# A change to a kernel

A Trainium2 kernel in raw Bass. Each change is traced through the code before it is run; then its result is given, and at the end why.

## The inputs

From the reference program:

~~~python
D_MODEL = 1024
BATCH = 1
SEQ = 256
DEPTH = 2
DEC_BATCH = 1
DEC_SEQ = 512
PAST_LEN = 128
GRID_W = 64
HEAD_DIM = 64
BRANCH_WIDTH = 256
N_BRANCHES = 4
NA_HEADS = 4
NA_KH_MAX = 8
NA_KW = 16
NA_QBLK_W = 16
NA_KBLK_W = NA_QBLK_W + NA_KW
ML_HEADS = 4
ML_CHUNK = 64
ML_N_GATES = 4
CONV_WIDTH = 31
ATT_Q_HEADS = 4
ATT_KV_HEADS = 2
ATT_GROUP = ATT_Q_HEADS // ATT_KV_HEADS
ATT_QBLK = 128
ROPE_THETA = 10000.0
ROPE_AXIS_DIM = HEAD_DIM // 2
MOE_GROUPS = 4
MOE_EXPERTS_PER_GROUP = 4
MOE_N_EXPERTS = MOE_GROUPS * MOE_EXPERTS_PER_GROUP
MOE_TOP_K = 2
MOE_D_EXPERT = 256
NORM_EPS = 1e-6
NEG_INF = -1e30
F32 = jnp.float32
NA_COLS = 3 * NA_HEADS * HEAD_DIM
ML_COLS = 4 * ML_HEADS * HEAD_DIM + ML_N_GATES * ML_HEADS
CONV_COLS = 2 * BRANCH_WIDTH
ATT_COLS = (ATT_Q_HEADS + 2 * ATT_KV_HEADS) * HEAD_DIM
IN_COLS = NA_COLS + ML_COLS + CONV_COLS + ATT_COLS
kernel_name = 'hybrid_bidir_encoder_na_mlstm_conv_gqa_hmoe'
~~~

The reference program's inputs, by name, type and shape:

~~~text
x_prompt: float32 [1, 256, 1024]
x_sample: float32 [1, 512, 1024]
norm_mix_g: float32 [2, 1024]
w_in: float32 [2, 1024, 2832]
na_rpb: float32 [2, 4, 15, 31]
ml_gate_b: float32 [2, 4, 4]
ml_norm_g: float32 [2, 256]
conv_dw_w: float32 [2, 31, 256]
conv_dw_b: float32 [2, 256]
conv_norm_g: float32 [2, 256]
conv_norm_b: float32 [2, 256]
att_q_norm_g: float32 [2, 64]
att_k_norm_g: float32 [2, 64]
w_branch: float32 [2, 4, 256, 1024]
w_gate: float32 [2, 1024, 4096]
b_gate: float32 [2, 4096]
w_out: float32 [2, 1024, 1024]
norm_ffn_g: float32 [2, 1024]
moe_w_group: float32 [2, 1024, 4]
moe_b_group: float32 [2, 4]
moe_w_expert: float32 [2, 1024, 4, 4]
moe_b_expert: float32 [2, 4, 4]
moe_w1: float32 [2, 16, 1024, 256]
moe_w3: float32 [2, 16, 1024, 256]
moe_w2: float32 [2, 16, 256, 1024]
final_norm_g: float32 [1024]
~~~

## The kernel

This version passes the check below. Parts that the changes do not touch are left out, as marked.

~~~python
from contextlib import ExitStack
import numpy as np
import concourse.bass as bass
from concourse import mybir
F32 = mybir.dt.float32
ALU = mybir.AluOpType
ACT = mybir.ActivationFunctionType
AX = mybir.AxisListType
P = 128
D = 1024
KD = D // P
L = 2
GROUPS = [(0, 2), (2, 4)]
T = sum(n for _, n in GROUPS)
TOK = T * P
HALF = TOK // 2
# ... lines 17 to 19 left out
HEADS = 4
TAPS = 31
PAD = TAPS // 2
NBR = 4
# ... lines 24 to 35 left out
CW = KD * 512
# ... lines 37 to 40 left out
SEGS = [(0, 256, 0), (256, 512, 256 + PAD)]
# ... lines 42 to 59 left out
def tile_group(tile):
    return 0 if tile < GROUPS[0][1] else 1
PROJ_UNITS = {"at": 6, "nv": 6, "mo": 6, "mg": 2}
PAIRED = ("cv", "gate", "ml", "na")
GATE_PAIRS = KD * NBR // 2
PRODUCTS = 7
CHUNK_NAMES = ["at", "cv", "gate0", "gate1", "gate2", "ml", "na", "mo", "nv", "gate3", "gate4", "gate5", "gate6",
               "gate7", "out0", "out1"]
def chunk_of(name, u, r=0):
    return CHUNK_NAMES.index("mo" if name == "mg" else f"gate{u // 2}" if name == "gate" else name)
def schedule():
    steps, count, at = [], {}, {}
    def add(kind, *key):
        i = count.get(kind, 0)
        count[kind] = i + 1
        at[(kind, *key)] = i
        steps.append((kind, i, key))
    def proj(name):
        for u in range(PROJ_UNITS[name]):
            add("proj", name, u)
    paired = [("cv", 0), ("cv", 1)] + [("gate", g) for g in range(6)] + [("ml", 0), ("ml", 1), ("na", 0), ("na", 1)]
    paired += [("gate", g) for g in range(6, GATE_PAIRS)]
    def product(name, g, r):
        add("proj", name, g, r)
        q = paired.index((name, g))
        if r == 2 and q + 1 < len(paired) and chunk_of(*paired[q + 1]) <= chunk_of(name, g) + 1:
            add("prep", *paired[q + 1])
    gates_left = iter([(g, r) for g in range(GATE_PAIRS) for r in range(PRODUCTS)])
    def gate(n, conv=False):
        for _ in range(n):
            product("gate", *next(gates_left))
            if conv:
                add("conv")
    def attention(name, fill, conv=False, late=()):
        late = list(late)
        pairs = [(name, tile, hp) for tile in range(T) for hp in range(HEADS // 2)]
        for i, u in enumerate(pairs):
            gate(fill(i), conv)
            if late:
                add("turn", *late.pop(0))
            add("ptrans", *u)
            if i + 1 < len(pairs):
                add("score", *pairs[i + 1])
                add("exp", *pairs[i + 1])
            if conv:
                add("conv")
            if i + 1 < len(pairs):
                add("norm", *pairs[i + 1])
            gate(2, conv)
            add("attend", *u)
    def first_scores(name):
        for kind in ("score", "exp", "norm"):
            add(kind, name, 0, 0)
    add("prep", "cv", 0)
    for u in range(PROJ_UNITS["at"]):
        add("proj", "at", u)
    add("rope", 1, 0)
    for i in range(2 * PRODUCTS):
        product("cv", i // PRODUCTS, i % PRODUCTS)
        if i in (1, 5):
            add("rope", 1, 1 + i // 5)
        if i in (3, 5, 7, 9, 11, 13):
            add("turn", "qk", (i - 3) // 2)
    add("glu")
    first_scores("at")
    attention("at", lambda i: 2 - i % 2, conv=True)
    for i in range(2 * PRODUCTS):
        product("ml", i // PRODUCTS, i % PRODUCTS)
        if 1 <= i <= T:
            add("turn", "cy", i - 1)
    for i in range(2 * PRODUCTS):
        product("na", i // PRODUCTS, i % PRODUCTS)
    add("cnorm")
    for u in range(PROJ_UNITS["mo"]):
        add("proj", "mo", u)
        if u == 4:
            add("ctanh")
    for u in range(PROJ_UNITS["mg"]):
        add("proj", "mg", u)
        add("turn", "cv", 2 * u)
        add("turn", "cv", 2 * u + 1)
    add("gates")
    add("bias")
    for u in range(PROJ_UNITS["nv"]):
        add("proj", "nv", u)
        if u == 0:
            add("turn", "cv", 4)
            add("turn", "cv", 5)
        if u == 3:
            add("mofold")
            first_scores("na")
    add("prep", "gate", 6)
    attention("na", lambda i: 1, late=[("am", t) for t in range(T)])
    pairs = [(g, hp) for hp in range(HEADS // 2) for g in range(len(GROUPS))]
# ... lines 154 to 161 stand in the diff
        for j in range(GROUPS[g][1]):
# ... lines 163 to 171 stand in the diff
                add("turn", "ml", j - 1)
        for s in range(2):
            add("ml", g, hp, s)
        add("msq", g, hp)
        gate(1)
    gate(1)
    add("mnorm", *pairs[-1])
    for n, after in ((1, (2, 3)), (1, (4, 5)), (1, ())):
        gate(n)
        for t in after:
            add("turn", "ml", t)
    assert next(gates_left, None) is None
    return steps, at, paired
def program(nc, x_prompt, x_sample, wd, wb, we, wr, pp_in, rows_in, gain_in, bias_in, ffn_in, consts_in, gate_dram, blocks, x_dram, y_prompt, y_sample):
    steps, at, paired = schedule()
    groups = {key: q for q, key in enumerate(paired)}
    units_of = {}
    for kind, i, key in steps:
        units_of[kind] = i + 1
    last_proj = {}
    for kind, i, key in steps:
        if kind == "proj":
            last_proj[chunk_of(*key)] = i
    tt, ts_, stt = nc.vector.tensor_tensor, nc.vector.tensor_scalar, nc.vector.scalar_tensor_tensor
    reduce_, scan, activate = nc.vector.tensor_reduce, nc.vector.tensor_tensor_scan, nc.scalar.activation
    ctx = ExitStack()
    with ctx:
        def sb(name, shape):
            return ctx.enter_context(nc.sbuf_tensor(name, shape, F32))
        def once(name):
            return ctx.enter_context(nc.semaphore(name))
        layer_sems = []
        def sem(name):
            s = ctx.enter_context(nc.semaphore(name))
            layer_sems.append(s.num)
            return s
        x = sb("x", [P, T, D])
        hT = sb("hT", [P, KD, TOK])
        ring = sb("ring", [P, 2, CW])
        wide = sb("wide", [P, CW])
        reg_a = sb("reg_a", [P, 4608])
        reg_b = sb("reg_b", [P, 6200])
        oT = sb("oT", [P, 8, TOK])
        cvx = sb("cvx", [P, 2, CONV_IN])
        consts = sb("consts", [P, C_N])
        rows = sb("rows", [P, R_N])
        pp = sb("pp", [P, PP_N])
        prob = sb("prob", [P, 2, 512])
        probT = sb("probT", [P, 2, 512])
        am_rows = sb("am_rows", [P, TOK])
        dg = sb("dg", [P, 2, 512])
        ones = sb("ones", [P, 4])
        gbuf = sb("gbuf", [P, 2, TOK])
        sums = sb("sums", [P, 2, HALF])
        small = sb("small", [P, 1024])
        slots = ctx.enter_context(nc.sbuf_tensor("slots", [P, T * TOP], mybir.dt.uint32))
        table_e = ctx.enter_context(nc.sbuf_tensor("table_e", [P, SPARE + 2], mybir.dt.int32))
        table_b = ctx.enter_context(nc.sbuf_tensor("table_b", [P, SPARE + 1], mybir.dt.int32))
        wr_sb = am_rows[:, 0:KD * (NG + NE)]
        ident = consts[:, C_ID:C_ID + P]
        cos = consts[:, C_COS:C_COS + 384].rearrange("p (t d) -> p t d", t=T)
        sin = consts[:, C_SIN:C_SIN + 384].rearrange("p (t d) -> p t d", t=T)
        win = consts[:, C_WIN:C_WIN + GRID]
        tri = consts[:, C_TRI:C_TRI + 256].rearrange("p (d t) -> p d t", d=2)
        iota = consts[:, C_IOTA:C_IOTA + SPARE]
        first_row = consts[:, C_ROW:C_ROW + NE]
        back_16 = consts[:, C_BACK:C_BACK + NE]
        before = consts[:, C_BEFORE:C_BEFORE + P]
        cvag = reg_a[:, 0:4 * TOK].rearrange("p (j t) -> p j t", j=4)
        cvy = reg_a[:, 0:2 * CONV_OUT].rearrange("p (j t) -> p j t", j=2)
        cvz = reg_a[:, 3072:4608].rearrange("p (t c) -> p t c", t=T)
        naqk = reg_a[:, 0:4 * TOK].rearrange("p (j t) -> p j t", j=4)
        nav = reg_a[:, 3072:4608].rearrange("p (t c) -> p t c", t=T)
        hm = reg_a[:, 0:1536].rearrange("p (t c) -> p t c", t=T)
        atr = reg_b[:, 0:3072].rearrange("p (t c) -> p t c", t=T)
        att = reg_b[:, 3072:5376].rearrange("p (j t) -> p j t", j=3)
        mlqk = reg_b[:, 0:3072].rearrange("p (j t) -> p j t", j=4)
        mlv = reg_b[:, 3072:4632].rearrange("p (t h c) -> p t h c", t=T, h=HEADS)
        mlv_flat = reg_b[:, 3072:4632 + P]
        mlo = reg_b[:, 4632:6168].rearrange("p (t c) -> p t c", t=T)
# ... lines 252 to 262 left out
        def t2_of(name, g):
            return (cvx[:, 0, 0:512] if name == "gate" and g >= 6 else dg[:, 1, :]).rearrange("p (k n) -> p k n", k=4)
        def out_of(name, g, n, hf):
            half = slice(hf * HALF, (hf + 1) * HALF)
            if name == "gate":
                return gbuf[:, (g + n) % 2, half]
            return {"cv": cvag, "na": naqk, "ml": mlqk}[name][:, 2 * g + n, half]
        def scale_of(name, g):
            return 0.5 if (name, g) == ("cv", 0) else HD ** -0.5 if (name, g) in (("na", 0), ("ml", 1)) else 1.0
        bias_tab = wide[:, :].rearrange("p (h r c) -> p h r c", h=HEADS, r=16)
        def mlw(g, s, d, j, lo, hi):
            n = GROUPS[g][1]
# ... lines 275 to 284 left out
        am = small[:, 200:248].rearrange("p (t d h) -> p t d h", t=T, d=2)
# ... lines 286 to 291 left out
        bank = [ctx.enter_context(nc.psum_tensor(f"bank{i}", [P, 512], F32)) for i in range(8)]
# ... lines 293 to 307 left out
        decay_mm, mlpv_mm = sem("decay_mm"), sem("mlpv_mm")
        a_mix, turn_ev, exp_done, pt_ev = sem("a_mix"), sem("turn_ev"), sem("exp_done"), sem("pt_ev")
# ... lines 310 to 319 left out
        lsig_min, rows_done, masked, mlh_done, mn_done = (sem("lsig_min"), sem("rows_done"), sem("masked"),
# ... lines 321 to 443 left out
        def rope(dve, done, part, piece):
# ... lines 445 to 453 left out
            elif piece == 1:
# ... lines 455 to 556 left out
        def turn_bank(name, t):
            return bank[2 + t % 2] if name in ("ml", "cv") else bank[3]
# ... lines 559 to 564 left out
        def mix_tensor(pe, layer):
# ... lines 566 to 596 left out
            def score(i, name, tile, hp):
                first, n = GROUPS[tile_group(tile)]
                tq, tk = slice(tile * P, (tile + 1) * P), slice(first * P, (first + n) * P)
                score_bank(pe, 2 * i + 1)
                if name == "at":
                    pe.wait_ge(turn_ev, at[("turn", "qk", first + n - 1)] + 1)
# ... lines 603 to 611 left out
            def ptrans(i, name, tile, hp):
                n = GROUPS[tile_group(tile)][1]
# ... lines 614 to 620 left out
            def attend(i, name, tile, hp):
                first, n = GROUPS[tile_group(tile)]
# ... lines 623 to 627 left out
                for k in range(n):
                    for s in range(2):
                        v = (atr[:, first + k, 384 + HD * s:384 + HD * (s + 1)] if name == "at"
                             else nav[:, first + k, P * hp + HD * s:P * hp + HD * (s + 1)])
# ... lines 632 to 634 left out
            def turn(i, name, t):
                if name in ("ml", "cv") and t >= 1:
                    pe.wait_ge(turn_ev, i - 1)
                elif i >= 1:
# ... lines 639 to 642 left out
                elif name == "cy":
                    pe.wait_ge(conv_done, 1)
                    first, _, off = SEGS[tile_group(t)]
                    o = off + t * P - first
                    parts = [cvy[:, j, o:o + P] for j in range(2)]
                elif name == "am":
                    pe.wait_ge(rows_done, 1)
                    parts = [am_rows[:, t * P:(t + 1) * P]]
                else:
# ... lines 652 to 654 left out
                    else:
                        pe.wait_ge(mn_done, 3 if t < GROUPS[0][1] else 4)
                        if t == 0:
                            pe.wait_ge(decay_done, 2 * units_of["decay"])
# ... lines 659 to 663 left out
            def decay(i, g, hp, s):
                first, n = GROUPS[g]
                h = 2 * hp + s
                pe.wait_ge(rows_done, 1)
                if i:
                    pe.wait_ge(decay_done, 2 * i)
                else:
                    pe.wait_ge(pt_ev, 2 * units_of["ptrans"])
                    pe.wait_ge(turn_ev, at[("turn", "am", T - 1)] + 1)
                for d in range(2):
                    own = slice(32 * d, 32 * d + 32)
                    nc.tensor.matmul(bank[2 + d][:, 0:n * P], ident[own, 32 * d + h:32 * d + h + 1].to_broadcast([32, P]),
                                     top_rows[own, first * P:(first + n) * P], start=True, stop=True).then_inc(decay_mm, 1)
            def mls(i, g, hp, j):
                first, n = GROUPS[g]
                tk = slice(first * P, (first + n) * P)
                evicted(pe, at[("proj", "mg", 1)])
                if j == 0 and at[("ml", g, hp, 0)]:
                    pe.wait_ge(mlh_done, at[("ml", g, hp, 0)])
                score_bank(pe, 2 * units_of["score"] + 2 * i + 1)
                for s in range(2):
                    part = slice(HD * s, HD * s + HD)
                    nc.tensor.matmul(bank[4 + s][:, 0:n * P], mlqk[part, 2 + hp, (first + j) * P:(first + j + 1) * P],
                                     mlqk[part, hp, tk], start=True, stop=True).then_inc(score_mm, 1)
            def ml(i, g, hp, s):
                first, n = GROUPS[g]
                pe.wait_ge(score_free, ATT_UNITS + 2 * (at[("mls", g, hp, n - 1)] + 1))
                if i == 0:
                    pe.wait_ge(head_done, units_of["attend"])
                elif s == 0:
                    pe.wait_ge(mlh_done, i - 1)
                for d in range(2):
                    for t in range(n):
                        js = range(t + 1) if d == 0 else range(t, n)
                        for j in js:
                            o = (first + j) * HEADS * (HD + 1) + (2 * hp + s) * (HD + 1)
# ... lines 700 to 702 left out
            for kind, i, key in steps:
                if key[:1] == ("at",) and kind == "proj":
                    continue
                if kind == "proj" and key[0] in PAIRED:
                    product(i, *key)
                elif kind in ("proj", "score", "ptrans", "attend", "turn", "decay", "mls", "ml"):
                    {"proj": proj, "score": score, "ptrans": ptrans, "attend": attend, "turn": turn,
                     "decay": decay, "mls": mls, "ml": ml}[kind](i, *key)
        def mix_scalar(act):
            done = Tally(act, a_mix)
            act.wait_ge(bgh_done, 1)
            at_over = at[("attend", "at", T - 1, HEADS // 2 - 1)] + 1
# ... lines 715 to 717 left out
            def proj(i, name, u):
# ... lines 719 to 723 left out
                if name == "mg":
                    ins = activate(top_rows[:, half], b[:, 0:HALF], ACT.Identity, bias=pp[:, PP_GB:PP_GB + 1])
                elif name == "mo":
                    ins = activate(mlo[:, u, :], b[:, 0:BW], ACT.Tanh, scale=0.5)
                else:
                    done(activate(nav[:, u, :], b[:, 0:BW], ACT.Copy))
                    done(activate(mlv[:, u, :, HD], ones[:, 0:HEADS], ACT.Copy))
                    ins = activate(mlv[:, u, :, 0:HD], b[:, BW:2 * BW].rearrange("p (h c) -> p h c", h=HEADS), ACT.Copy)
                out(ins, i)
            def product(i, name, g, r):
                b, scale = bank[i % 2][:, 0:HALF], scale_of(name, g)
                if r in (0, 2, 3):
                    act.wait_ge(proj_mm, i + 1)
                    out(activate(sums[:, r // 2 if r < 3 else 0, :], b, ACT.Copy, scale=scale), i)
                if name != "gate" and (name, g) != ("cv", 1):
                    if r == 6:
                        act.wait_ge(proj_mm, i + 1)
                        out(activate(out_of(name, g, 0, 1), b, ACT.Copy, scale=scale), i)
                    return
                half = lambda n: bg_half[:, 2 * g + n:2 * g + n + 1] if name == "gate" else 0.0
                def tanh(n, hf):
                    evicted(act, i - 1)
                    c = out_of(name, g, n, hf)
                    done(activate(c, c, ACT.Tanh, scale=0.5, bias=half(n)), cv_tanh if name == "cv" else None)
                def store(n):
                    if name == "cv":
                        return
                    slot = (g + n) % 2
                    act.dma_start(gate_dram[2 * g + n], gbuf[:, slot, :]).then_inc(gate_out[slot], 16)
                if r == 2:
                    tanh(0, 0)
                if r == 5:
                    tanh(1, 1)
                if r == 6:
                    tanh(1, 0)
                    store(1)
                    act.wait_ge(proj_mm, i + 1)
                    out(activate(out_of(name, g, 0, 1), b, ACT.Tanh, scale=0.5, bias=half(0)), i)
                    store(0)
            def exp(i, name, tile, hp):
                S = GROUPS[tile_group(tile)][1] * P
                for s in range(2):
                    act.wait_ge(max_done, 2 * i + s + 1)
                    if i >= 1:
                        act.wait_ge(pt_mm, 2 * i + s - 1)
                    src = bank[4 + s][:, 0:S] if name == "at" else prob[:, s, 0:S]
                    done(activate(prob[:, s, 0:S], src, ACT.Exp, bias=negm[:, s:s + 1],
                                  accum_out=rsum[:, s:s + 1]), exp_done)
            def ptrans(i, name, tile, hp):
                S = GROUPS[tile_group(tile)][1] * P
                for s in range(2):
                    act.wait_ge(pt_mm, 2 * i + s + 1)
                    if i >= 1:
                        act.wait_ge(pv_mm, i)
                    done(activate(probT[:, s, 0:S], pt_bank[s][:, 0:S], ACT.Copy), pt_ev)
            def turn(i, name, t):
                act.wait_ge(turn_mm, i + 1)
                tok = slice(t * P, (t + 1) * P)
                two = turn_bank(name, t)[:, 0:2 * P].rearrange("p (j c) -> p j c", j=2)
                if name == "qk":
                    done(activate(att[:, 0:2, tok], two, ACT.Copy, scale=HD ** -0.5))
                    ins = activate(att[:, 2, tok], bank[3][:, 2 * P:3 * P], ACT.Copy)
                elif name == "cy":
                    ins = activate(cvz[:, t, :], bank[3][:, 0:BW], ACT.Copy)
                elif name == "am":
                    q = bank[3][:, 0:P].rearrange("p (q r) -> p q r", q=4)
                    done(activate(am[:, t, :, :], q[:, 0:2, 0:HEADS], ACT.Copy))
                    ins = activate(em[:, t, :, :], q[:, 2:4, 0:HEADS], ACT.Exp, scale=-1.0)
                else:
                    n = {"ml": 1, "cv": 2}[name]
                    ins = activate(oT[:, 2 * n:2 * n + 2, tok], two, ACT.Copy, scale=0.5)
                done(ins, turn_ev)
            def gates():
                act.wait_ge(lsig_min, 1)
                r = sum_rows[0:64, :]
                done(activate(r, top_rows[64:128, :], ACT.Abs))
                done(activate(r, r, ACT.Exp, scale=-1.0))
                done(activate(r, r, ACT.Ln, bias=1.0), lsig_ln)
            def dexp(i2, g, hp, s, d):
                first, n = GROUPS[g]
                S = n * P
                i = i2 // 2
                if i == 0:
                    act.wait_ge(score_free, ATT_UNITS)
# ... lines 808 to 819 stand in the diff
            def ctanh(i):
                act.wait_ge(cz_done, 1)
                done(activate(cvt, cvz, ACT.Tanh, scale=0.5), ctanh_done)
            for kind, i, key in steps:
                if key[:1] == ("at",) and kind == "proj":
                    continue
                if kind == "gates":
                    gates()
                elif kind == "proj" and key[0] in PAIRED:
                    product(i, *key)
                elif kind in ("proj", "exp", "ptrans", "turn", "dexp", "ctanh"):
                    {"proj": proj, "exp": exp, "ptrans": ptrans, "turn": turn, "dexp": dexp,
                     "ctanh": ctanh}[kind](i, *key)
        def mix_vector(dve, layer):
            done = Tally(dve, v_mix)
            at_over = at[("attend", "at", T - 1, HEADS // 2 - 1)] + 1
            if layer:
                dve.wait_ge(x_saved, 16 * T)
            dve.wait_ge(ht_ev, 2 * T)
            done(tt(s_of[0], quarter[1][0], quarter[1][1], ALU.add), s_done)
            done(tt(s_of[1], s_of[0], quarter[0][0], ALU.subtract), s_done)
            done(tt(s_of[2], quarter[0][0], quarter[1][0], ALU.subtract), s_done)
            done(tt(s_of[3], quarter[0][1], s_of[1], ALU.subtract), s_done)
            h4 = lambda a: a.rearrange("p t (h d) -> p t h d", d=HD)
            row = lambda o, n: rows[:, o:o + n].unsqueeze(1).to_broadcast([P, T, n])
            def product(i, name, g, r):
                b, scale = bank[i % 2][:, 0:HALF], scale_of(name, g)
                if r in (1, 4, 5):
                    dve.wait_ge(proj_mm, i + 1)
                    n, hf, held = {1: (0, 0, i - 1), 4: (1, 1, i - 1), 5: (1, 0, i - 3)}[r]
                    dve.wait_ge(proj_ev[held % 2], held // 2 + 1)
                    if name == "gate" and g and r != 5:
                        dve.wait_ge(gate_out[(g + n) % 2], 16 * g)
                    if r == 1 and name == "na":
                        dve.wait_ge(turn_mm, at[("turn", "cy", T - 1)] + 1)
                    if r == 1 and name == "ml":
                        dve.wait_ge(pv_mm, at_over)
                    stt(out_of(name, g, n, hf), b, scale, sums[:, 1 if r == 5 else 0, :], ALU.mult, ALU.add
                        ).then_inc(proj_ev[i % 2], 1)
                    dve.wait_ge(proj_ev[i % 2], i // 2 + 1)
            def glu(i):
                dve.wait_ge(pads_done, 1)
                evicted(dve, at[("proj", "cv", 1, PRODUCTS - 1)])
                dve.wait_ge(cv_tanh, 3)
                for lo, n, off in SEGS:
                    done(stt(cvx[:, :, PAD + off:PAD + off + n], cvag[:, 2:4, lo:lo + n], 1.0,
                             cvag[:, 0:2, lo:lo + n], ALU.add, ALU.mult))
            def conv(i):
                n = units_of["conv"]
                for k, j in [divmod(o, 2) for o in range(2 * TAPS * i // n, 2 * TAPS * (i + 1) // n)]:
                    w, y, src = pp[:, PP_CW + TAPS * j + k:PP_CW + TAPS * j + k + 1], cvy[:, j, :], cvx[
                        :, j, k:k + CONV_OUT]
                    last = conv_done if (k, j) == (TAPS - 1, 1) else None
                    if k == 0:
                        done(ts_(y, src, w, pp[:, PP_CB + j:PP_CB + j + 1], ALU.mult, ALU.add), last)
                    else:
                        done(stt(y, src, w, y, ALU.mult, ALU.add), last)
            def score(i, name, tile, hp):
                S = GROUPS[tile_group(tile)][1] * P
                for s in range(2):
                    scores, m = bank[4 + s][:, 0:S], negm[:, s:s + 1]
                    dve.wait_ge(score_mm, 2 * i + s + 1)
                    if i >= 1:
                        dve.wait_ge(exp_done, 2 * i + s - 1)
                    if name == "na":
                        dve.wait_ge(pt_mm, 2 * i + s - 1)
                        r = tile - GROUPS[tile_group(tile)][0]
                        grid = lambda a: a.rearrange("p (r c) -> p r c", c=GRID)
                        done(tt(grid(prob[:, s, 0:S]), grid(scores),
                                bias_tab[:, 2 * hp + s, 7 - 2 * r:7 - 2 * r + S // GRID, :], ALU.add), score_free)
                        scores = prob[:, s, 0:S]
                    done(reduce_(m, scores, AX.X, ALU.max, negate=True), max_done)
            def norm(i, name, tile, hp):
                S = GROUPS[tile_group(tile)][1] * P
                for s in range(2):
                    dve.wait_ge(exp_done, 2 * i + s + 1)
                    done(nc.vector.reciprocal(rrec[:, s:s + 1], rsum[:, s:s + 1]))
                    done(ts_(prob[:, s, 0:S], prob[:, s, 0:S], rrec[:, s:s + 1], None, ALU.mult), scaled)
            def attend(i, name, tile, hp):
                dve.wait_ge(pv_mm, i + 1)
                n = {"na": 0, "at": 3}[name]
                done(nc.vector.tensor_copy(oT[:, 2 * n + hp, tile * P:(tile + 1) * P], bank[7][:, 0:P]), head_done)
            def cnorm(i):
                dve.wait_ge(turn_ev, at[("turn", "cy", T - 1)] + 1)
                z, per_token = cvz, lambda a: a.unsqueeze(2).to_broadcast([P, T, BW])
                done(reduce_(lmean, z, AX.X, ALU.add))
                done(ts_(lmean, lmean, 1.0 / BW, None, ALU.mult))
                done(tt(z, z, per_token(lmean), ALU.subtract))
                done(tt(cvt, z, z, ALU.mult))
                done(reduce_(msq[:, 0:T], cvt, AX.X, ALU.add))
                done(ts_(msq[:, 0:T], msq[:, 0:T], 1.0 / BW, EPS, ALU.mult, ALU.add), mix_var)
                dve.wait_ge(mix_rs, 3)
                done(tt(z, z, per_token(rstd[:, 0:T]), ALU.mult))
                done(tt(z, z, row(R_CG, BW), ALU.mult))
                done(tt(z, z, row(R_CB, BW), ALU.add), cz_done)
                dve.wait_ge(ctanh_done, 1)
                done(stt(z, cvt, 1.0, z, ALU.add, ALU.mult), cn_done)
            def bias(i):
                dve.wait_ge(bias_in_sem, 16)
                t = wide[:, :].rearrange("p (a c) -> p a c", c=GRID)
                done(tt(t, t, win.unsqueeze(1).to_broadcast([P, CW // GRID, GRID]), ALU.add), bias_done)
            def gates():
                fw, bw = slice(0, 32), slice(32, 64)
                evicted(dve, at[("proj", "mg", 1)])
                done(ts_(am_rows[0:64, :], top_rows[64:128, :], 0.0, None, ALU.min), lsig_min)
                dve.wait_ge(lsig_ln, 1)
                done(tt(am_rows[0:64, :], am_rows[0:64, :], sum_rows[0:64, :], ALU.subtract))
                for g, (first, n) in enumerate(GROUPS):
                    lo, S = first * P, n * P
                    seg = slice(lo, lo + S)
                    done(scan(sum_rows[0:64, seg], ones[0:64, 0:1].to_broadcast([64, S]), am_rows[0:64, seg], 0.0, ALU.mult, ALU.add))
                    done(nc.vector.tensor_copy(dg[bw, 0, 1:S], sum_rows[bw, lo:lo + S - 1]))
                    done(nc.vector.memset(dg[bw, 0, 0:1], 0.0))
                    done(tt(am_rows[fw, seg], top_rows[fw, seg], sum_rows[fw, seg], ALU.subtract))
                    done(tt(am_rows[bw, seg], top_rows[bw, seg], dg[bw, 0, 0:S], ALU.add))
                    done(scan(top_rows[fw, seg], am_rows[fw, seg], am_rows[fw, seg], NEG, ALU.max, ALU.max))
                    back = am_rows[bw, seg][:, ::-1]
                    done(scan(top_rows[bw, seg][:, ::-1], back, back, NEG, ALU.max, ALU.max))
                    done(tt(am_rows[64:96, seg], top_rows[fw, seg], sum_rows[fw, seg], ALU.add))
                    done(tt(am_rows[96:128, seg], top_rows[bw, seg], dg[bw, 0, 0:S], ALU.subtract),
                         rows_done if g == 1 else None)
            def decay(i, g, hp, s):
                n = GROUPS[g][1]
                S = n * P
                blocks = lambda a: a.rearrange("p (j c) -> p j c", c=P)
                if i:
                    dve.wait_ge(decay_done, 2 * i)
                for d in range(2):
                    dve.wait_ge(decay_mm, 2 * i + d + 1)
                    done(tt(blocks(dg[:, d, 0:S]), blocks(bank[2 + d][:, 0:S]),
                            tri[:, d, :].unsqueeze(1).to_broadcast([P, n, P]), ALU.add), masked)
            def mls(i, g, hp, j):
                S = GROUPS[g][1] * P
                for s in range(2):
                    dve.wait_ge(decay_done, 2 * at[("decay", g, hp, s)] + 2)
                    dve.wait_ge(score_mm, 2 * units_of["score"] + 2 * i + s + 1)
                    b = bank[4 + s]
                    w0, w1 = mlw(g, s, 0, j, j * P, S), mlw(g, s, 1, j, 0, (j + 1) * P)
                    done(tt(w0, b[:, j * P:S], w0, ALU.mult))
                    done(tt(w1, b[:, 0:(j + 1) * P], w1, ALU.mult), score_free)
            def ml(i, g, hp, s):
                first, n = GROUPS[g]
                h = 2 * hp + s
                dve.wait_ge(turn_ev, at[("turn", "am", T - 1)] + 1)
                dve.wait_ge(mlpv_mm, i + 1)
                num = [ml_bank[s][d][:, 0:P * n].rearrange("p (t c) -> p t c", c=P) for d in range(2)]
                for d in range(2):
                    done(nc.vector.tensor_copy(den[:, d, 0:n], num[d][:, :, HD]))
                done(stt(den2[:, :, 0:n], den[:, :, 0:n], -1.0, den[:, :, 0:n], ALU.mult, ALU.max))
                e = em[:, first:first + n, :, h].rearrange("p t d -> p d t")
                done(tt(den2[:, :, 0:n], den2[:, :, 0:n], e, ALU.max))
                done(nc.vector.reciprocal(den[:, :, 0:n], den2[:, :, 0:n]))
                o, tmp = hm[:, first:first + n, HD * h:HD * h + HD], prob[:, 0, 0:HD * n].rearrange("p (t c) -> p t c", c=HD)
                r = [den[:, d, 0:n].unsqueeze(2).to_broadcast([P, n, HD]) for d in range(2)]
                done(tt(o, num[0][:, :, 0:HD], r[0], ALU.mult))
                done(tt(tmp, num[1][:, :, 0:HD], r[1], ALU.mult))
                done(tt(o, o, tmp, ALU.add), mlh_done)
            def mofold(i):
                done(stt(mlo, mlo, 1.0, row(R_ML, BW), ALU.add, ALU.mult))
            def heads_of(a, g, hp):
                first, n = GROUPS[g]
                return a[:, first:first + n, P * hp:P * hp + P]
            def msq_of(a, q, n):
                return a[:, 8 * q:8 * q + 2 * n]
            def msq_step(i, g, hp):
                n = GROUPS[g][1]
                h = heads_of(hm, g, hp)
                sq = prob[:, 1, 0:n * P].rearrange("p (t c) -> p t c", c=P)
                m = msq_of(msq, i, n)
                done(tt(sq, h, h, ALU.mult))
                done(reduce_(m, prob[:, 1, 0:n * P].rearrange("p (a d) -> p a d", d=HD), AX.X, ALU.add))
                done(ts_(m, m, 1.0 / HD, EPS, ALU.mult, ALU.add), mix_var)
            def mnorm(i, g, hp):
                n = GROUPS[g][1]
                dve.wait_ge(mix_rs, 4 + i)
                h = heads_of(hm, g, hp)
                h4v = h.rearrange("p t (h d) -> p t h d", d=HD)
                r = msq_of(rstd, i, n).rearrange("p (t h) -> p t h", t=n).unsqueeze(3).to_broadcast([P, n, 2, HD])
                done(tt(h4v, h4v, r, ALU.mult))
                done(tt(h, h, heads_of(mlo, g, hp), ALU.mult), mn_done)
            for kind, i, key in steps:
                if key[:1] == ("at",) and kind == "proj":
                    continue
                if kind == "gates":
                    gates()
                elif kind == "proj":
                    if key[0] in PAIRED:
                        product(i, *key)
                elif kind == "rope":
                    rope(dve, done, *key)
                elif kind in ("glu", "conv", "cnorm", "bias", "score", "norm", "attend", "decay", "mls", "ml", "mofold",
                              "msq", "mnorm"):
                    {"glu": glu, "conv": conv, "cnorm": cnorm, "bias": bias, "score": score,
                     "norm": norm, "attend": attend, "decay": decay, "mls": mls, "ml": ml,
                     "mofold": mofold, "msq": msq_step, "mnorm": mnorm}[kind](i, *key)
        def mix_gpsimd(pool, layer):
            done = Tally(pool, p_mix)
            tensor_ = nc.gpsimd.tensor_tensor
            pool.memset(cvx[:, :, :], 0.0).then_inc(pads_done, 1)
            def power(r, o, n):
                pool.wait_ge(mix_var, r)
                tensor_(rstd[:, o:o + n], msq[:, o:o + n], nhalf[:, 0:n], ALU.pow).then_inc(mix_rs, 1)
            def prep(i, name, g):
                b11, b12, b21, b22 = weights_of(name, g)
                c, q = chunk_of(name, g), groups[name, g]
                wait_chunk(pool, layer, c)
                if q:
                    pool.wait_ge(proj_mm, at[("proj", *paired[q - 1], 2)] + 1)
                if (name, g) == ("gate", 6):
                    pool.wait_ge(conv_done, 1)
                done(tensor_(b12, b12, b11, ALU.subtract), t_done)
                done(tensor_(t2_of(name, g), b22, b12, ALU.subtract), t_done)
            def product(i, name, g, r):
                b11, b12, b21, b22 = weights_of(name, g)
                pool.wait_ge(proj_mm, i + 1)
                if r == 0:
                    done(tensor_(b11, t2_of(name, g), b11, ALU.subtract), t_done)
                else:
                    done(tensor_(b21, b21, t2_of(name, g), ALU.subtract), t_done)
            for kind, i, key in steps:
                if key[:1] == ("at",) and kind == "proj":
                    continue
                if kind == "rope" and key[1] == 0:
                    rope_power(pool, key[0])
                elif kind == "cnorm":
                    power(3, 0, T)
                elif kind == "msq":
                    power(4 + i, 8 * i, 2 * GROUPS[key[0]][1])
                elif kind == "prep":
                    prep(i, *key)
                elif kind == "proj" and key[0] in PAIRED and key[2] < 2:
                    product(i, *key)
        def mix(layer):
            with nc.Block() as block:
                @block.sync
                def _(sp):
                    head_sync(sp, layer)
                    sp.wait_ge(ht_ev, 2 * T)
                    for c in range(2, MIX_CHUNKS):
                        sp.wait_ge(proj_mm, last_proj[c - 2] + 1)
                        load_chunk(sp, layer, c)
                        if layer == 0:
                            for e in range(2 * (c - 2), min(2 * (c - 1), NE)):
                                sp.dma_start(expert_rows[e], h_flat).then_inc(rows_init, 16)
                    sp.wait_ge(proj_mm, last_proj[MIX_CHUNKS - 2] + 1)
                    load_gates(sp, 0)
                    sp.wait_ge(mlpv_mm, units_of["ml"])
                    load_branch(sp, layer, 0)
                @block.gpsimd
                def _(pool):
                    head_gpsimd(pool, layer)
                    mix_gpsimd(pool, layer)
                @block.tensor
                def _(pe):
                    head_tensor(pe, layer)
                    mix_tensor(pe, layer)
                @block.scalar
                def _(act):
                    head_scalar(act, layer)
                    mix_scalar(act)
                @block.vector
                def _(dve):
                    head_vector(dve, layer)
                    mix_vector(dve, layer)
        def tail(layer):
            flat = hT[:, :, :].rearrange("p a b -> p (a b)")
            h_rows = flat.rearrange("p (t d) -> p t d", t=T)
            x_in = [flat[:, s * D:(s + 1) * D] for s in range(2)]
            xT = [flat[:, (2 + s) * D:(3 + s) * D].rearrange("p (k c) -> p k c", k=KD) for s in range(2)]
            y_sb = [flat[:, (4 + s) * D:(5 + s) * D] for s in range(2)]
            up_w = [up_slot[s].rearrange("p (k n) -> p k n", k=KD) for s in range(SLOTS)]
            down_w = [down_slot[s].rearrange("p (k n) -> p k n", k=2) for s in range(SLOTS)]
            hidb = [prob[:, s, 0:DE] for s in range(2)]
            thb = [prob[:, s, DE:2 * DE] for s in range(2)]
            hidT = [hidb[s].rearrange("p (k c) -> p k c", k=2) for s in range(2)]
            block_rows = blocks.rearrange("(b p) d -> b p d", p=P)
            s_last, t_last = LAST % 2, LAST % SLOTS
# ... lines 1097 to 1127 left out
            with nc.Block() as block:
# ... lines 1129 to 1393 left out
                def _(dve):
# ... lines 1395 to 1399 left out
                    for q, (m, n, hf) in enumerate(units):
                        dve.wait_ge(gates_back[m % 2], 16 * (m // 2 + 1))
                        dve.wait_ge(branch_mm, q + 1)
                        gate = ring[:, m % 2, n * TOK + hf * HALF:n * TOK + (hf + 1) * HALF]
                        to, tmp = mT[:, m, half[hf]], dg[:, 0, 0:HALF]
                        done(stt(tmp if n else to, gate, 1.0, bank[q % 8][:, 0:HALF], ALU.add, ALU.mult), gated)
# ... lines 1406 to 1541 left out
        for layer in range(L):
            mix(layer)
            tail(layer)
            first, last = min(layer_sems), max(layer_sems)
            assert last - first + 1 == len(layer_sems)
            nc.gpsimd.sem_clear(range(first, last + 1))
            nc.all_engine_barrier()
        finish()
def constants():
# ... lines 1551 to 1554 left out
    for tile in range(T):
        tok = (tile - GROUPS[tile_group(tile)][0]) * P + p
# ... lines 1557 to 1572 left out
def laid_out(a):
    kp = lambda w: np.moveaxis(w.reshape(w.shape[0], KD, P, -1), 1, 2).reshape(w.shape[0], P, -1)
    w = a["w_in"]
    na, ml, gt, cv, at = 0, 768, 768 + 1024, 768 + 1040, 768 + 1040 + 512
    last = np.zeros((L, D, 512), w.dtype)
    last[:, :, 0:BW] = w[:, :, ml + 768:ml + 1024]
# ... lines 1579 to 1582 left out
    gate = a["w_gate"].reshape(L, D, NBR, KD, P)
    att_q = w[:, :, at:at + BW].reshape(L, D, 2, 2, HD).transpose(0, 1, 3, 2, 4).reshape(L, D, BW)
    chunks = {"cv": w[:, :, cv:cv + 512], "at": np.concatenate([att_q, w[:, :, at + BW:at + 512]], 2),
              "na": w[:, :, na:na + 512], "ml": w[:, :, ml:ml + 512], "mo": last,
              "nv": np.concatenate([w[:, :, na + 512:na + 768], w[:, :, ml + 512:ml + 768]], 2)}
    chunks |= {f"gate{m}": gate[:, :, :, m].reshape(L, D, 512) for m in range(KD)}
# ... lines 1589 to 1610 left out
    bias = a["na_rpb"][:, :, r[:, :, None, None], off[None, None]]
    bias = bias.transpose(0, 2, 4, 1, 3, 5).reshape(L, P, CW)
    return dict(x_prompt=a["x_prompt"], x_sample=a["x_sample"], wd=wd, wb=wb, we=we, wr=wr, pp=pp, rows=rows,
                gain=np.concatenate([a["norm_mix_g"], a["final_norm_g"].reshape(1, D)]), bias=bias, ffn=a["norm_ffn_g"], consts=constants())
# ... lines 1615 to 1628 left out
        args.append(nc.dram_tensor(name, shape, F32, kind="ExternalOutput").ap())
# ... lines 1630 to 1632 left out
~~~

## The check

Each version is built for the chip and then run in the instruction-level simulator with its race detector on. The run must end, and the outputs must be finite and agree with the reference within bounds. A version can fail by a data race, a semaphore race, a deadlock, NaN or inf, wrong values, a read of memory that it has not written, or a refusal by the build. The simulator fills memory that was never written with NaN and refuses most reads of bytes that still belong to an earlier tile. The race detector takes semaphore waits and drains, with what follows from them, as order. Queue order serves between TensorE's matmuls and transposes, except in the row-tile case below; on another engine it does not order a compute instruction's write after an earlier compute instruction's read, whatever the distance. It also counts as data races, when nothing orders them, two engines on one PSUM bank and 32-partition quadrant, reads included; two matmuls from different row tiles of one tiling mode into one bank and quadrant; and two Pool instructions in which different Q7 cores both read or both write the same 16 partitions, the cores being counted from each operand's start partition. A wait on an engine's compute instruction covers its earlier compute instructions. Most reads of SBUF or PSUM bytes last written under another tensor's name are refused, padding included.

## Change 1, to the kernel above

~~~diff
--- before.py
+++ after.py
@@ -154,8 +154,12 @@
     def decay(n, *key):
         add("decay", *key)
         add("dexp", *key, 0)
-        gate(n)
-        add("dexp", *key, 1)
+        if GROUPS[key[0]][1] == 2:
+            add("dexp", *key, 1)
+            gate(n)
+        else:
+            gate(n)
+            add("dexp", *key, 1)
     decay(1, *pairs[0], 0)
     decay(1, *pairs[0], 1)
     for q, (g, hp) in enumerate(pairs):
@@ -163,9 +167,9 @@
             add("mls", g, hp, j)
             if q + 1 < len(pairs) and j < 2:
                 decay(1, *pairs[q + 1], j)
-                gate(1)
+                gate(2 if GROUPS[g][1] == 2 else 1)
             else:
-                gate(2)
+                gate(1 if j >= 2 else 2)
             if q and j == 0:
                 add("mnorm", *pairs[q - 1])
             if q == 3 and j in (1, 2):
@@ -808,12 +812,15 @@
                     act.wait_ge(pv_mm, units_of["attend"])
                 elif i >= 4:
                     act.wait_ge(mlpv_mm, i - 3)
-                act.wait_ge(masked, 2 * i + d + 1)
+                act.wait_ge(decay_mm, 2 * i + d + 1)
                 for j in range(n):
                     a = am[:, first + j, d, 2 * hp + s:2 * hp + s + 1]
                     lo, hi = ((j + 1) * P, S) if d == 0 else (0, j * P)
                     if hi > lo:
                         done(activate(mlw(g, s, d, j, lo, hi), bank[2 + d][:, lo:hi], ACT.Exp, bias=a, scale=-1.0))
+                act.wait_ge(masked, 2 * i + d + 1)
+                for j in range(n):
+                    a = am[:, first + j, d, 2 * hp + s:2 * hp + s + 1]
                     ins = activate(mlw(g, s, d, j, j * P, (j + 1) * P), dg[:, d, j * P:(j + 1) * P], ACT.Exp, bias=a,
                                    scale=-1.0)
                     done(ins, decay_done if j == n - 1 else None)
~~~

### Trace

1. Hunks in order.
 - Hunk 1, `schedule()`, inner `decay`: for groups with two tiles, `("dexp", *key, 1)` is placed before `gate(n)`. Four-tile groups keep the old order.
 - Hunk 2, main loop over `pairs`: `gate(1)` after a nested decay becomes 2 when the current `g` has two tiles. The else branch gives 1 when `j >= 2`. This touches the `gates_left` iterator and the order of the gate products on banks 0 and 1.
 - Hunk 3, Scalar `dexp`: the leading wait becomes `decay_mm` at `2 * i + d + 1`. The off-diagonal exponentials read `bank[2 + d]` after that wait. `masked` is awaited only before a second loop over the `dg` diagonal blocks. It touches banks 2 and 3, `mlw`, `am`, `dg` and `decay_done`.

2. Gate count: does `gates_left` still come out exactly?
 - It holds 16 * 7 = 112 items, and the end asserts that it is empty.
 - `GROUPS = [(0, 2), (2, 4)]` gives n = 2 for g = 0 and n = 4 for g = 1. The pairs are (0,0), (1,0), (0,1), (1,1).
 - q = 0 (n = 2): j = 0 and 1 each nest a decay and now take 2 instead of 1, so +2.
 - q = 1 (n = 4): j = 0, 1 nest a decay with 1 as before. j = 2, 3 take 1 instead of 2, so -2.
 - q = 2: +2, as for q = 0.
 - q = 3: q + 1 = 4 is out of range. j = 0, 1 take 2 as before and j = 2, 3 take 1, so -2.
 - The net is zero, and `decay(n)` still takes n in both branches. The iterator and the assertion are satisfied.

3. Moved dexp: can moving `dexp 1` before the gate product close a cycle?
 - For i = 0, key (0,0,0), the steps are decay 0, dexp 0, dexp 1, gate.
 - TensorE issues both decay matmuls in the decay step, before the gate product, so `decay_mm` reaches 2 without Scalar's gate work.
 - Vector also does both masks in its decay step, so `masked` reaches 2.
 - For i >= 4, Scalar waits `mlpv_mm >= i - 3` in dexp 0 already. The moved dexp 1 asks for the same value.
 - Nothing that dexp 1 needs sits in the gate product behind it, so there is no new cycle.

4. Counts of `decay_done`: is the mapping unchanged?
 - dexp (i, d) still increments it once, in the second loop at `j == n - 1`. Two increments per decay remain, in order d = 0, 1.
 - TensorE's `pe.wait_ge(decay_done, 2 * i)` and Vector's `dve.wait_ge(decay_done, 2 * i)` still name the finish of decay i - 1.
 - The off-diagonal activations precede the counted one on Scalar, and a wait on an engine's compute instruction covers its earlier compute instructions. The next matmul into banks 2 and 3 therefore stays behind Scalar's reads.

5. Data of the early read: are the bank contents and the bias ready?
 - Scalar waits for `decay_mm >= 2 * i + d + 1`, which is attached to the matmul itself, so the bank holds the row broadcast.
 - For i = 0, `am` was written by Scalar's `am` turns. TensorE waits `turn_ev` at `("turn", "am", T - 1)` + 1 before that matmul, so the chain through `decay_mm` also orders the bias.
 - Values are also unaffected: the off-diagonal blocks read the unmasked bank both before and after the change, and the diagonal reads `dg` after `masked`.

6. Bank sharing: what did the old `masked` wait separate?
 - Vector's decay has `dve.wait_ge(decay_mm, 2 * i + d + 1)`, followed by a `tt` with inputs `blocks(bank[2 + d][:, 0:S])` and `tri`, incrementing `masked`.
 - It reads columns 0:S of bank 2 + d on all 128 partitions.
 - Scalar now does `act.wait_ge(decay_mm, 2 * i + d + 1)` followed by `activate(mlw(g, s, d, j, lo, hi), bank[2 + d][:, lo:hi], ...)`.
 - At i = 0, g = 0, n = 2, S = 256, d = 0: j = 0 gives lo = 128, hi = 256, so Scalar reads bank 2 columns 128:256. j = 1 gives 256, 256 and is skipped.
 - Both engines are released by `decay_mm >= 1` and then read bank 2 in all four quadrants.

7. Does any other wait order the two reads at i = 0?
 - Scalar's extra waits for i == 0 are `score_free >= ATT_UNITS` and `pv_mm >= units_of["attend"]`. Both concern attention work that ended before this decay, so neither covers the mask `tt`.
 - Vector has no wait for `decay_done` when i = 0, and its only wait ahead of the mask in the d = 0 pass is `decay_mm`.
 - `done` is a `Tally` of the engine's own semaphore. Its body is left out, but Scalar's is built on `a_mix` and Vector's on `v_mix`. Nothing printed makes one engine wait on the other's tally.
 - So the pair is unordered in both directions. The Trainium skill's PSUM page says two engines reading one bank and quadrant together collide, reads against reads included, and that colliding readers mostly get wrong data.

8. A middle trip and the last.
 - i = 2, key (1,0,0), n = 4, S = 512, d = 1: j = 1 gives lo = 0, hi = 128, j = 2 gives 0:256, j = 3 gives 0:384. Scalar reads bank 3 after `decay_mm >= 6`, and Vector reads bank 3 columns 0:512 after the same value.
 - Scalar's earlier wait in dexp d = 0 was `masked >= 5`, which covers the bank 2 mask only. The bank 3 mask is the sixth.
 - i = 7, key (1,1,1): `mlpv_mm >= 4` names an old `ml` unit, and `decay_done >= 14` on Vector names decay 6. Neither touches mask 7.
 - The overlap therefore exists on all eight decays, in both directions d.

9. The remaining new overlap: `mlw` written before `masked`. Vector's mask writes only `dg`, and the Scalar writes go to `mlw`, whose placement is left out. The waits on `pv_mm` and `mlpv_mm` that protected those bytes are kept. No second fault is visible here.

10. Weighing. The gate totals balance, the queues do not block each other and the values are computed from the right data. Against this, Scalar's off-diagonal exponentials and Vector's mask addition read the same PSUM bank and quadrants, both released by one `decay_mm` value with no wait between them. It is met first at decay 0 of layer 0, in bank 2. The check counts such reads as a data race, so the forecast is a bank conflict reported by the race detector.

Verdict before the run: it fails with a data race (chance of passing: 4 in 100).

### Result

The version failed with a data race.

~~~text
PsumBankConflict: PSUM bank conflict (core 0): Activation READ(bank2) and the earlier DVE READ(bank2) both use PSUM bank 2, partitions 0-31, and nothing orders them: the earlier instruction is DVE instruction #379 and engine Activation is only synchronized with DVE instructions through #377.
Prior Instruction I-5083 : DVE TensorTensor wait:S[decay_mm]>=1 out=[dt.float32@dg_set:[[1024, 128], [1, 256]]] in=[dt.float32@bank2_set:[[512, 128], [1, 256]], dt.float32@consts_set+960:[[1388, 128], [0, 2], [1, 128]]] op=AluOpType.add  update:S[masked]++1
Current Instruction I-3631 : ACT Activation wait:S[decay_mm]>=1 out=[dt.float32@wide_set+2816:[[4096, 128], [1, 128]]] in=[dt.float32@bank2_set+128:[[512, 128], [1, 128]], dt.float32@small_set+200:[[1024, 128], [1, 1]], -1, 0] func=ActivationFunctionType.Exp  update:S[a_mix]++1
~~~

## Trying a fix

Step 6 found it: I-5083 is Vector's mask, I-3631 Scalar's off-diagonal read, both released by `decay_mm` at 1 on bank 2. Coverage through #377 stops short of mask #379. Scalar's first loop can wait for `masked`, because that mask already completes before the diagonal pass.

~~~diff
--- before.py
+++ after.py
@@ -813,5 +813,5 @@
                 elif i >= 4:
                     act.wait_ge(mlpv_mm, i - 3)
-                act.wait_ge(decay_mm, 2 * i + d + 1)
+                act.wait_ge(masked, 2 * i + d + 1)
                 for j in range(n):
                     a = am[:, first + j, d, 2 * hp + s:2 * hp + s + 1]
~~~

With `masked >= 2 * i + d + 1` ahead of the first loop, Vector's read of `bank[2 + d]` has ended before Scalar's begins, for every decay and both directions. The split loops, the earlier second `dexp` and the new gate placement stay, and no count changes. The later `masked` wait is already satisfied. The remaining risk is a second fault in the moved steps that the first one hid; the 112 gate products still balance, so this weighs little. Chance of passing: 91 in 100.

The patched version passed the check.

The run confirms that the one changed wait passes the check; the patched version was not run on a chip. The patch cures the fault by ordering Scalar's bank read after Vector's mask. It gives up the start of the off-diagonal exponentials before the mask, and leaves the second `masked` wait redundant. The schedule hunks and split loops stay, and the passing run covers them together, not one by one. Vector's mask could instead wait for Scalar's off-diagonal reads, through a further count; that was not tried.

## Why change 1 failed

The deciding rule comes from the Trainium skill's PSUM page and the check: two engines that access one bank and quadrant must be ordered, even when both only read. In the kernel before the change the same reads stood behind `act.wait_ge(masked, 2 * i + d + 1)`, ahead of the single loop, which protected them.

A chip could be harmed too, when the two reads overlap in time (not run). The PSUM page reports `PSUM_COLLISION` for overlapping reads by these two engines, with colliding readers mostly getting wrong data.

The trace in hindsight. The forecast was right. Steps 6 and 7 decided it and hold: the one set the two waits side by side, the other excluded the remaining waits. The gate totals of step 2 recount to +2, -2, +2, -2, and the patched version passed with them. Step 7 had to leave the body of `Tally` open; the message settles that no hidden ordering came from it. Step 9 rests on the left-out placement of `mlw`; the message shows one output of it, `wide_set+2816`, and the patched version met no fault there, though its writes again follow `masked`. Step 8's later decays follow from the code but the failing run stopped before it could show them, and the message does not name the layer given in step 10.

To carry over. When a wait on one PSUM reader's completion is weakened to a wait on the producer, check whether that reader on another engine uses the same bank and quadrant. Two reads by different engines there still need an order between them.
